# A change to a kernel

A Trainium2 kernel in Tile. Each change is traced through the code before it is run; then its result is given, and at the end why.

## The reference

~~~python
import numpy as np
def setup_inputs():
    batch = 8
    seq_len = 2048
    n_heads = 8
    d_head = 64
    return {
        "x": np.random.randn(batch, seq_len, n_heads, d_head).astype(np.float32),
        "cos": np.random.randn(seq_len, d_head // 2).astype(np.float32),
        "sin": np.random.randn(seq_len, d_head // 2).astype(np.float32),
    }
def reference(x: np.ndarray, cos: np.ndarray, sin: np.ndarray) -> np.ndarray:
    x1 = x[..., : x.shape[-1] // 2]
    x2 = x[..., x.shape[-1] // 2 :]
    cos = cos[None, :, None, :]
    sin = sin[None, :, None, :]
    out1 = x1 * cos - x2 * sin
    out2 = x1 * sin + x2 * cos
    return np.concatenate([out1, out2], axis=-1)
import numpy as _np_drawn
_drawn = setup_inputs
def setup_inputs():
    _np_drawn.random.seed(90595198)
    return _drawn()
~~~

## The kernel

This version passes the check below.

~~~python
import dataclasses
from contextlib import ExitStack
import concourse.bass as bass
import concourse.tile as tile
from concourse import bass_utils, mybir
from concourse._compat import with_exitstack
@with_exitstack
def kernel_body(
    ctx: ExitStack,
    tc: tile.TileContext,
    x: bass.AP,
    cos: bass.AP,
    sin: bass.AP,
    out: bass.AP,
):
    nc = tc.nc
    keep = tc.keep_in_program_order
    f32 = mybir.dt.float32
    PSUM = bass.MemoryType.PSUM
    B, S, H, D = x.shape
    Dh = D // 2
    P = 128
    HD = H * D
    R = S // P
    ROW = R * HD
    UNIT = 4 * HD
    NBUF = 5
    C = 512
    last = B - 1
    xv = x.rearrange("b (q r) h d -> b q (r h d)", q=P)
    ov = out.rearrange("b (q r) h d -> b q (r h d)", q=P)
    cos_src = cos.rearrange("(q r) d -> q r d", q=P)
    sin_src = sin.rearrange("(q r) d -> q r d", q=P)
    const_pool = ctx.enter_context(tc.tile_pool(name="const", bufs=1))
    tab_pool = ctx.enter_context(tc.tile_pool(name="tab", bufs=1, space=PSUM))
    oa_pool = ctx.enter_context(tc.tile_pool(name="oa", bufs=1, space=PSUM))
    ob_pool = ctx.enter_context(tc.tile_pool(name="ob", bufs=1, space=PSUM))
    t1_pool = ctx.enter_context(tc.tile_pool(name="t1p", bufs=2))
    t2_pool = ctx.enter_context(tc.tile_pool(name="t2p", bufs=3))
    xpool = ctx.enter_context(tc.tile_pool(name="xpool", bufs=NBUF))
    cos_sb = const_pool.tile([P, R, Dh], f32, tag="cb")
    sin_sb = const_pool.tile([P, R, Dh], f32, tag="sb")
    eye = const_pool.tile([P, P], f32, tag="eye")
    neye = const_pool.tile([P, P], f32, tag="neye")
    cos_ps = tab_pool.tile([P, R, Dh], f32, tag="cp")
    sin_ps = tab_pool.tile([P, R, Dh], f32, tag="sp")
    xts = {}
    def spans(sizes):
        lo = 0
        for n in sizes:
            yield lo, n
            lo += n
    def load(b):
        xt = xpool.tile([P, ROW], f32, tag="xt", name=f"xt{b}")
        for lo, n in spans([UNIT, UNIT, 2 * UNIT] if b == 0 else [ROW]):
            keep(nc.sync.dma_start(out=xt[:, lo : lo + n], in_=xv[b, :, lo : lo + n]))
            if b == 0 and lo == 0:
                keep(nc.sync.dma_start(out=cos_sb, in_=cos_src))
        xts[b] = xt
    def store(b, lo, n):
        queue = nc.sync if b == last else nc.scalar
        lo, n = lo * HD, n * HD
        keep(queue.dma_start(out=ov[b, :, lo : lo + n], in_=xts[b][:, lo : lo + n]))
    keep(nc.scalar.dma_start(out=sin_sb, in_=sin_src))
    for b in range(NBUF):
        load(b)
    keep(nc.gpsimd.memset(eye, 0.0))
    keep(
        nc.gpsimd.affine_select(
            out=eye,
            in_=eye,
            compare_op=mybir.AluOpType.not_equal,
            fill=1.0,
            base=0,
            pattern=[[-1, P]],
            channel_multiplier=1,
        )
    )
    keep(nc.scalar.mul(neye, eye, -1.0))
    keep(nc.scalar.copy(sin_ps, sin_sb))
    keep(nc.vector.tensor_copy(cos_ps, cos_sb))
    def tiles(b):
        if b == 0:
            return [2, 2, 4, 4, 4], "DCDCD"
        if b == last:
            return [4, 4, 4, 2, 2], "CDCDC"
        return [4, 4, 4, 4], "CDDD"
    def drains(b):
        if b == 0:
            return [2, 2, 2, 2, 4, 4], "BABAAA"
        if b == last:
            return [4, 2, 2, 2, 2, 2, 2], "ABABABA"
        return [4, 2, 4, 2, 4], "ABABA"
    def shares(b):
        if b == 0:
            return [4] * 4
        if b == last:
            return [8, 4, 4]
        return [R]
    def products(b, r0, nr, kind):
        n = nr * HD
        xk = xts[b][:, r0 * HD : r0 * HD + n].rearrange("p (r k d) -> p r k d", r=nr, d=Dh)
        def rep(a):
            a = a[:, r0 : r0 + nr, :]
            return dataclasses.replace(a, ap=[a.ap[0][:], a.ap[1][:], [0, 2 * H], a.ap[-1][:]])
        t1 = t1_pool.tile([P, n], f32, tag="t1")
        t2 = t2_pool.tile([P, n], f32, tag="t2")
        t1k = t1.rearrange("p (r k d) -> p r k d", r=nr, d=Dh)
        t2k = t2.rearrange("p (r k d) -> p r k d", r=nr, d=Dh)
        if kind == "D":
            keep(nc.gpsimd.tensor_mul(out=t2k, in0=xk, in1=rep(sin_sb)))
        keep(nc.vector.tensor_mul(out=t1k, in0=xk, in1=rep(cos_ps)))
        if kind == "C":
            keep(nc.vector.tensor_mul(out=t2k, in0=xk, in1=rep(sin_ps)))
        return t1, t2
    PAIR = 2 * H
    def drain(b, r0, nr, which, parts):
        n = nr * HD
        if which == "A":
            o = oa_pool.tile([P, n], f32, tag="oa")
        else:
            o = ob_pool.tile([P, n], f32, tag="ob")
        for r in range(r0, r0 + nr, 2):
            lo, t1, t2 = next(p for p in parts if p[0] <= r < p[0] + p[1].shape[-1] // HD)
            gs = slice((r - lo) * H, (r - lo) * H + PAIR)
            t1u = t1.rearrange("p (g u d) -> p g u d", u=2, d=Dh)
            t2u = t2.rearrange("p (g u d) -> p g u d", u=2, d=Dh)
            for u in range(2):
                at = u * (n // 2) + (r - r0) // 2 * C
                oc = o[:, at : at + C]
                nc.tensor.matmul(oc, eye, t1u[:, gs, u, :], start=True, stop=False)
                nc.tensor.matmul(
                    oc, eye if u else neye, t2u[:, gs, 1 - u, :], start=False, stop=True
                )
        xu = xts[b][:, r0 * HD : r0 * HD + n].rearrange("p (g u d) -> p u g d", u=2, d=Dh)
        keep(nc.scalar.copy(xu, o.rearrange("p (u g d) -> p u g d", u=2, d=Dh)))
    for b in range(B):
        sizes, kinds = tiles(b)
        pending = [(lo, n, w) for (lo, n), w in zip(spans(drains(b)[0]), drains(b)[1])]
        outs = list(spans(shares(b)))
        parts = []
        for (r0, nr), kind in zip(spans(sizes), kinds):
            parts.append((r0, *products(b, r0, nr, kind)))
            while pending and pending[0][0] + pending[0][1] <= r0 + nr:
                lo, n, which = pending.pop(0)
                drain(b, lo, n, which, parts)
                while outs and sum(outs[0]) <= lo + n:
                    store(b, *outs.pop(0))
        if b + NBUF <= last:
            load(b + NBUF)
_INS = ['x', 'cos', 'sin']
_OUTS = [((8, 2048, 8, 64), 'float32')]
def kernel(**inputs):
    import numpy as _np
    import concourse.bacc as _bacc
    import concourse.tile as _tile
    from concourse import mybir as _mybir
    from concourse.bass_utils import run_bass_kernel_spmd as _run
    nc = _bacc.Bacc("TRN2", target_bir_lowering=False, num_devices=1)
    arrays, args = {}, []
    for name in _INS:
        a = _np.ascontiguousarray(inputs[name])
        if a.dtype.kind in "iu":
            a = a.astype(_np.int64)
        arrays[f"in_{name}_dram"] = a
        args.append(nc.dram_tensor(f"in_{name}_dram", a.shape, _mybir.dt.from_np(a.dtype), kind="ExternalInput").ap())
    for i, (shape, dtype) in enumerate(_OUTS):
        dt = _mybir.dt.from_np(_np.dtype(dtype))
        args.append(nc.dram_tensor(f"out_{i}_dram", shape, dt, kind="ExternalOutput").ap())
    with _tile.TileContext(nc) as tc:
        kernel_body(tc, *args)
    r = _run(nc, [arrays], core_ids=[0])
    got = tuple(r.results[0][f"out_{i}_dram"] for i in range(len(_OUTS)))
    return got[0]
~~~

## The check

Each version is built for the chip and then run in the instruction-level simulator with its race detector on. The run must end, and the outputs must be finite and agree with the reference within bounds. A version can fail by a data race, a semaphore race, a deadlock, NaN or inf, wrong values, a read of memory that it has not written, or a refusal by the build. The simulator fills memory that was never written with NaN and refuses most reads of bytes that still belong to an earlier tile. Tile gives a tile its slot at its first write; tiles of one tag take their slots in the order in which the code first writes them, while other ready work may be reordered; a deadlock over slots is found when the kernel is built. The race detector takes semaphore waits and drains, with what follows from them, as order. Queue order serves between TensorE's matmuls and transposes, except in the row-tile case below; on another engine it does not order a compute instruction's write after an earlier compute instruction's read, whatever the distance. It also counts as data races, when nothing orders them, two engines on one PSUM bank and 32-partition quadrant, reads included; two matmuls from different row tiles of one tiling mode into one bank and quadrant; and two Pool instructions in which different Q7 cores both read or both write the same 16 partitions, the cores being counted from each operand's start partition. A wait on an engine's compute instruction covers its earlier compute instructions. Most reads of SBUF or PSUM bytes last written under another tensor's name are refused, padding included.

## Change 1, to the kernel above

~~~diff
--- before.py
+++ after.py
@@ -31,41 +31,67 @@
     ov = out.rearrange("b (q r) h d -> b q (r h d)", q=P)
     cos_src = cos.rearrange("(q r) d -> q r d", q=P)
     sin_src = sin.rearrange("(q r) d -> q r d", q=P)
-    const_pool = ctx.enter_context(tc.tile_pool(name="const", bufs=1))
-    tab_pool = ctx.enter_context(tc.tile_pool(name="tab", bufs=1, space=PSUM))
-    oa_pool = ctx.enter_context(tc.tile_pool(name="oa", bufs=1, space=PSUM))
-    ob_pool = ctx.enter_context(tc.tile_pool(name="ob", bufs=1, space=PSUM))
-    t1_pool = ctx.enter_context(tc.tile_pool(name="t1p", bufs=2))
-    t2_pool = ctx.enter_context(tc.tile_pool(name="t2p", bufs=3))
-    xpool = ctx.enter_context(tc.tile_pool(name="xpool", bufs=NBUF))
-    cos_sb = const_pool.tile([P, R, Dh], f32, tag="cb")
-    sin_sb = const_pool.tile([P, R, Dh], f32, tag="sb")
-    eye = const_pool.tile([P, P], f32, tag="eye")
-    neye = const_pool.tile([P, P], f32, tag="neye")
-    cos_ps = tab_pool.tile([P, R, Dh], f32, tag="cp")
-    sin_ps = tab_pool.tile([P, R, Dh], f32, tag="sp")
-    xts = {}
-    def spans(sizes):
-        lo = 0
-        for n in sizes:
-            yield lo, n
-            lo += n
+    pool = ctx.enter_context(tc.tile_pool(name="sb", bufs=1))
+    psum = ctx.enter_context(tc.tile_pool(name="ps", bufs=1, space=PSUM))
+    def sb(name, shape):
+        return pool.tile([P] + shape, f32, tag=name, name=name)
+    cos_sb = sb("cos_sb", [R, Dh])
+    sin_sb = sb("sin_sb", [R, Dh])
+    sgn = sb("sgn", [R, 2, Dh])
+    eye = sb("eye", [P])
+    xts = [sb(f"xt{i}", [ROW]) for i in range(NBUF)]
+    t2s = {"b4": sb("t2b4", [4 * HD]), "b2": sb("t2b2", [2 * HD])}
+    t2s["a0"] = sb("t2a0", [5 * HD])
+    t2s["a1"] = sb("t2a1", [5 * HD])
+    t1 = psum.tile([P, 5 * HD], f32, tag="t1", name="t1")
+    cos_ps = psum.tile([P, R, Dh], f32, tag="cp", name="cos_ps")
+    o = psum.tile([P, 2 * C], f32, tag="o", name="o")
+    class Count:
+        def __init__(self, name):
+            self.sem = nc.alloc_semaphore(name)
+            self.n = 0
+        def by(self, ins, n=1):
+            ins.then_inc(self.sem, n)
+            self.n += n
+            return self.n
+    def wait(engine, count, n):
+        engine.wait_ge(count.sem, n)
+    crit = tc.tile_critical(no_gpsimd_drain=True)
+    crit.__enter__()
+    dve, prod, mm, act = (Count(n) for n in ("dve", "prod", "mm", "act"))
+    pair = {"a0": Count("pair0"), "a1": Count("pair1")}
+    landed = {}
+    stored = {}
+    free = {k: None for k in t2s}
+    t1_read = None
     def load(b):
-        xt = xpool.tile([P, ROW], f32, tag="xt", name=f"xt{b}")
-        for lo, n in spans([UNIT, UNIT, 2 * UNIT] if b == 0 else [ROW]):
-            keep(nc.sync.dma_start(out=xt[:, lo : lo + n], in_=xv[b, :, lo : lo + n]))
+        parts = [(0, 4), (4, 4), (8, 8)] if b == 0 else [(0, R)]
+        if b >= NBUF:
+            for s in stored[b - NBUF]:
+                wait(nc.sync, s, 16)
+        for lo, n in parts:
+            s = Count(f"ld{b}_{lo}")
+            cols = slice(lo * HD, (lo + n) * HD)
+            s.by(nc.sync.dma_start(out=xts[b % NBUF][:, cols], in_=xv[b, :, cols]), 16)
+            for r in range(lo, lo + n):
+                landed[(b, r)] = s
             if b == 0 and lo == 0:
-                keep(nc.sync.dma_start(out=cos_sb, in_=cos_src))
-        xts[b] = xt
-    def store(b, lo, n):
-        queue = nc.sync if b == last else nc.scalar
-        lo, n = lo * HD, n * HD
-        keep(queue.dma_start(out=ov[b, :, lo : lo + n], in_=xts[b][:, lo : lo + n]))
-    keep(nc.scalar.dma_start(out=sin_sb, in_=sin_src))
+                cos_in.by(nc.sync.dma_start(out=cos_sb, in_=cos_src), 16)
+    def store(b, lo, n, needs):
+        engine = nc.sync if b == last else nc.scalar
+        for count, v in needs:
+            wait(engine, count, v)
+        s = Count(f"st{b}_{lo}")
+        cols = slice(lo * HD, (lo + n) * HD)
+        s.by(engine.dma_start(out=ov[b, :, cols], in_=xts[b % NBUF][:, cols]), 16)
+        stored.setdefault(b, []).append(s)
+    cos_in, sin_in = Count("cos_in"), Count("sin_in")
+    sin_in.by(nc.scalar.dma_start(out=sin_sb, in_=sin_src), 16)
     for b in range(NBUF):
         load(b)
-    keep(nc.gpsimd.memset(eye, 0.0))
-    keep(
+    eye0 = prod.by(nc.gpsimd.memset(eye, 0.0))
+    wait(nc.gpsimd, prod, eye0)
+    eye_done = prod.by(
         nc.gpsimd.affine_select(
             out=eye,
             in_=eye,
@@ -76,78 +102,129 @@
             channel_multiplier=1,
         )
     )
-    keep(nc.scalar.mul(neye, eye, -1.0))
-    keep(nc.scalar.copy(sin_ps, sin_sb))
-    keep(nc.vector.tensor_copy(cos_ps, cos_sb))
-    def tiles(b):
+    wait(nc.scalar, sin_in, 16)
+    nsin_done = act.by(nc.scalar.mul(sgn[:, :, 0, :], sin_sb, -1.0))
+    psin_done = act.by(nc.scalar.copy(sgn[:, :, 1, :], sin_sb))
+    wait(nc.vector, cos_in, 16)
+    cos_done = dve.by(nc.vector.tensor_copy(cos_ps, cos_sb))
+    def repeat(table, n):
+        dims = [table.ap[0][:], table.ap[1][:], [0, n]] + [d[:] for d in table.ap[2:]]
+        return dataclasses.replace(table, ap=dims)
+    def region(b, lo, n):
+        return xts[b % NBUF][:, lo * HD : (lo + n) * HD]
+    waited = set()
+    seen = set()
+    def sines(b, lo, n, buf):
+        xt = region(b, lo, n)
+        t2 = t2s[buf][:, : n * HD]
+        if free[buf]:
+            wait(nc.gpsimd, *free[buf])
+        if landed[(b, lo)] not in waited:
+            waited.add(landed[(b, lo)])
+            wait(nc.gpsimd, landed[(b, lo)], 16)
+        count = pair.get(buf, prod)
+        if b == 0 and lo == 0:
+            xu = xt.rearrange("p (g u d) -> p g u d", u=2, d=Dh)
+            tu = t2.rearrange("p (g u d) -> p g u d", u=2, d=Dh)
+            for u, tab in ((1, sin_sb), (0, sgn[:, :, 0, :])):
+                wait(nc.gpsimd, *((act, nsin_done) if u == 0 else (sin_in, 16)))
+                done = count.by(
+                    nc.gpsimd.tensor_mul(
+                        out=tu[:, :, u, :].rearrange("p (r h) d -> p r h d", h=H),
+                        in0=xu[:, :, 1 - u, :].rearrange("p (r h) d -> p r h d", h=H),
+                        in1=repeat(tab[:, lo : lo + n, :], H),
+                    )
+                )
+            wait(nc.gpsimd, act, psin_done)
+            return done
+        x5 = xt.rearrange("p (r h u d) -> p r h u d", r=n, h=H, u=2)
+        swapped = dataclasses.replace(
+            x5, offset=x5.offset + Dh, ap=[d[:] for d in x5.ap[:3]] + [[-Dh, 2], x5.ap[4][:]]
+        )
+        return count.by(
+            nc.gpsimd.tensor_mul(
+                out=t2.rearrange("p (r h u d) -> p r h u d", r=n, h=H, u=2),
+                in0=swapped,
+                in1=repeat(sgn[:, lo : lo + n], H),
+            )
+        )
+    def cosines(out, b, lo, n):
+        return nc.vector.tensor_mul(
+            out=out.rearrange("p (r k d) -> p r k d", r=n, d=Dh),
+            in0=region(b, lo, n).rearrange("p (r k d) -> p r k d", r=n, d=Dh),
+            in1=repeat(cos_ps[:, lo : lo + n, :], 2 * H),
+        )
+    def on_vector(b, lo, n, buf):
+        nonlocal t1_read
+        sines(b, lo, n, buf)
+        if landed[(b, lo)] not in seen:
+            seen.add(landed[(b, lo)])
+            wait(nc.vector, landed[(b, lo)], 16)
+        wait(nc.vector, dve, t1_read or cos_done)
+        both = pair[buf].by(cosines(t1[:, : n * HD], b, lo, n))
+        wait(nc.vector, pair[buf], both)
+        t1_read = dve.by(
+            nc.vector.tensor_add(
+                out=region(b, lo, n), in0=t1[:, : n * HD], in1=t2s[buf][:, : n * HD]
+            )
+        )
+        free[buf] = (dve, t1_read)
+        return dve, t1_read
+    copied = None
+    def on_tensor(b, lo, n, buf):
+        nonlocal copied
+        made = sines(b, lo, n, buf)
+        wait(nc.vector, prod, made)
+        seen.add(landed[(b, lo)])
+        ready = dve.by(cosines(region(b, lo, n), b, lo, n))
+        xt = region(b, lo, n)
+        t2 = t2s[buf]
+        wait(nc.tensor, dve, ready)
+        for j in range(0, n, 2):
+            if copied:
+                wait(nc.tensor, act, copied)
+            for k in range(2):
+                cs = slice((j + k) * HD, (j + k + 1) * HD)
+                oc = o[:, k * C : (k + 1) * C]
+                nc.tensor.matmul(oc, eye, xt[:, cs], start=True, stop=False)
+                ins = nc.tensor.matmul(oc, eye, t2[:, cs], start=False, stop=True)
+            summed = mm.by(ins)
+            wait(nc.scalar, mm, summed)
+            copied = act.by(nc.scalar.copy(xt[:, j * HD : (j + 2) * HD], o))
+        free[buf] = (mm, summed)
+        return act, copied
+    wait(nc.tensor, prod, eye_done)
+    for b in range(B):
         if b == 0:
-            return [2, 2, 4, 4, 4], "DCDCD"
-        if b == last:
-            return [4, 4, 4, 2, 2], "CDCDC"
-        return [4, 4, 4, 4], "CDDD"
-    def drains(b):
-        if b == 0:
-            return [2, 2, 2, 2, 4, 4], "BABAAA"
-        if b == last:
-            return [4, 2, 2, 2, 2, 2, 2], "ABABABA"
-        return [4, 2, 4, 2, 4], "ABABA"
-    def shares(b):
-        if b == 0:
-            return [4] * 4
-        if b == last:
-            return [8, 4, 4]
-        return [R]
-    def products(b, r0, nr, kind):
-        n = nr * HD
-        xk = xts[b][:, r0 * HD : r0 * HD + n].rearrange("p (r k d) -> p r k d", r=nr, d=Dh)
-        def rep(a):
-            a = a[:, r0 : r0 + nr, :]
-            return dataclasses.replace(a, ap=[a.ap[0][:], a.ap[1][:], [0, 2 * H], a.ap[-1][:]])
-        t1 = t1_pool.tile([P, n], f32, tag="t1")
-        t2 = t2_pool.tile([P, n], f32, tag="t2")
-        t1k = t1.rearrange("p (r k d) -> p r k d", r=nr, d=Dh)
-        t2k = t2.rearrange("p (r k d) -> p r k d", r=nr, d=Dh)
-        if kind == "D":
-            keep(nc.gpsimd.tensor_mul(out=t2k, in0=xk, in1=rep(sin_sb)))
-        keep(nc.vector.tensor_mul(out=t1k, in0=xk, in1=rep(cos_ps)))
-        if kind == "C":
-            keep(nc.vector.tensor_mul(out=t2k, in0=xk, in1=rep(sin_ps)))
-        return t1, t2
-    PAIR = 2 * H
-    def drain(b, r0, nr, which, parts):
-        n = nr * HD
-        if which == "A":
-            o = oa_pool.tile([P, n], f32, tag="oa")
+            plan = [("V", 0, 4, "a0"), ("T", 4, 4, "b4"), ("V", 8, 4, "a1"), ("V", 12, 4, "a0")]
+            shares = [(0, 4), (4, 4), (8, 4), (12, 4)]
+        elif b == last:
+            plan = [("T", 0, 4, "b4"), ("V", 4, 4, "a0"), ("V", 8, 4, "a1"), ("V", 12, 4, "a0")]
+            shares = [(0, 8), (8, 4), (12, 4)]
         else:
-            o = ob_pool.tile([P, n], f32, tag="ob")
-        for r in range(r0, r0 + nr, 2):
-            lo, t1, t2 = next(p for p in parts if p[0] <= r < p[0] + p[1].shape[-1] // HD)
-            gs = slice((r - lo) * H, (r - lo) * H + PAIR)
-            t1u = t1.rearrange("p (g u d) -> p g u d", u=2, d=Dh)
-            t2u = t2.rearrange("p (g u d) -> p g u d", u=2, d=Dh)
-            for u in range(2):
-                at = u * (n // 2) + (r - r0) // 2 * C
-                oc = o[:, at : at + C]
-                nc.tensor.matmul(oc, eye, t1u[:, gs, u, :], start=True, stop=False)
-                nc.tensor.matmul(
-                    oc, eye if u else neye, t2u[:, gs, 1 - u, :], start=False, stop=True
-                )
-        xu = xts[b][:, r0 * HD : r0 * HD + n].rearrange("p (g u d) -> p u g d", u=2, d=Dh)
-        keep(nc.scalar.copy(xu, o.rearrange("p (u g d) -> p u g d", u=2, d=Dh)))
-    for b in range(B):
-        sizes, kinds = tiles(b)
-        pending = [(lo, n, w) for (lo, n), w in zip(spans(drains(b)[0]), drains(b)[1])]
-        outs = list(spans(shares(b)))
-        parts = []
-        for (r0, nr), kind in zip(spans(sizes), kinds):
-            parts.append((r0, *products(b, r0, nr, kind)))
-            while pending and pending[0][0] + pending[0][1] <= r0 + nr:
-                lo, n, which = pending.pop(0)
-                drain(b, lo, n, which, parts)
-                while outs and sum(outs[0]) <= lo + n:
-                    store(b, *outs.pop(0))
+            plan = [("T", 0, 4, "b4"), ("V", 4, 5, "a0"), ("T", 9, 2, "b2"), ("V", 11, 5, "a1")]
+            shares = [(0, R)]
+        done = []
+        for kind, lo, n, buf in plan:
+            done.append((lo, n) + (on_vector if kind == "V" else on_tensor)(b, lo, n, buf))
+            while shares and sum(shares[0]) <= lo + n:
+                s0, sn = shares.pop(0)
+                needs = {}
+                for d0, dn, count, v in done:
+                    if s0 <= d0 < s0 + sn:
+                        needs[count] = max(v, needs.get(count, 0))
+                if b == last and not shares:
+                    final = (s0, sn)
+                    crit_needs = needs
+                else:
+                    store(b, s0, sn, needs.items())
         if b + NBUF <= last:
             load(b + NBUF)
+    store(last, *final, crit_needs.items())
+    for b in range(last + 1 - NBUF, B):
+        for s in stored[b]:
+            wait(nc.sync, s, 16)
+    crit.__exit__(None, None, None)
 _INS = ['x', 'cos', 'sin']
 _OUTS = [((8, 2048, 8, 64), 'float32')]
 def kernel(**inputs):
~~~

### Trace

1. The diff in order.
- Pools: all pools become `sb` and `ps` with one tag per tile. The new tiles are `sgn`, five `xts`, four `t2s`, and in PSUM `t1` and `o`, beside `cos_ps`.
- `Count`, `wait`, `tile_critical`: hand-made semaphores replace Tile's own.
- `load`/`store`: one semaphore per DMA, with slots `b % NBUF`.
- Setup: `eye`, `sgn`, `cos_ps` with waits.
- `sines`, `cosines`, `on_vector`, `on_tensor`: the products and the two ways of summing.
- Main loop: `plan`, `shares`, a deferred last store, closing waits.

2. Space. PSUM: `t1` is 5*512*4 = 10240 bytes, five banks; `cos_ps` is 2048, one bank; `o` is 4096, two banks. That makes eight, exactly the number the Trainium skill gives in its PSUM page. SBUF per partition: 5*32768 = 163840, plus 2048+2048+4096+512, plus 8192+4096+10240+10240, gives 205312. The usable figure of about 208 KiB is 212992, and the old version used 209920. It fits.

3. Arithmetic. `sgn[:, :, 0, :]` is -sin and `sgn[:, :, 1, :]` is sin. `swapped` starts Dh later with step -32 count 2, so u=0 reads x2 and u=1 reads x1. Hence t2 is (-x2 sin, x1 sin), and x*cos added to it gives both reference halves. In the first tile, `((1, sin_sb), (0, sgn[:, :, 0, :]))` with `1 - u` gives the same. The lowest address of `swapped` is the region's start, so it stays in bounds.

4. Operand shapes. Is the Pool product with free dims r, h, u, d legal? `swapped` has r step 512 and h step 64 with count 8, so r and h form one run of step 64: three free dims. `repeat(sgn[:, lo : lo + n], H)` has [64,n],[0,8],[32,2],[1,32], whose last two form one run of 64: three again. The output is contiguous. Every operand can be expressed in three dims, but whether the builder folds them is not printed. All are SBUF, so Pool touches no PSUM. VectorE has one PSUM input in `cosines` (`cos_ps`) and one in the add (`t1`).

5. Setup order. `wait(nc.gpsimd, prod, eye0)` separates memset from `affine_select`, and `wait(nc.tensor, prod, eye_done)` with value 2 covers `eye`. ScalarE waits `sin_in` 16 before making `sgn`, act 1 and 2. Pool waits `sin_in`, act 1, and then act 2 after the first tile, before any full `sgn` read. `cos_ps` is written under dve 1, and the first consumer is `on_vector` with `t1_read or cos_done`, so dve 1 is waited for.

6. Can different increments meet a wait on `pair`? First use, b=0: Pool adds two, VectorE one; `both` is 3, the sum of all increments so far. Could a later Pool increment stand in for the missing one? The next use of a0 begins with `wait(nc.gpsimd, *free[buf])`, on the dve value of an add which itself waited for 3. Thus Pool cannot run ahead. Afterwards each use adds two: a0 at lo=12 reaches 5. In b=1, a0 at lo=4 again waits for the previous add. VectorE's own next increment follows a dve wait. The other counts have one incrementing engine each: `prod` Pool, `dve` VectorE, `mm` TensorE, `act` ScalarE. Every DMA has its own semaphore waited to 16, so no two transfers share a count.

7. `on_vector` memory. For b=1, lo=4, n=5: Pool reads x rows 4–8 and writes `t2s["a0"]`; VectorE writes `t1` after `wait(nc.vector, dve, t1_read or cos_done)`, which closes the write-after-read and write-after-write on `t1`. The add overwrites x only after `both`, so both readers are finished. The add frees a0 through dve. Nothing but VectorE touches the banks of `t1` and `cos_ps`.

8. `on_tensor` memory. For b=0, lo=4: Pool waits `ld0_4` and writes b4. VectorE waits `prod` at `made`, so Pool's reads are finished and, transitively, the load has landed before the in-place `cosines`. Marking `seen` without a direct wait is therefore sound. TensorE waits `ready`, which carries Pool's t2 with it. Is `o` reused too early? At j=2 `wait(nc.tensor, act, copied)` precedes the matmuls, while ScalarE waits `mm` at `summed`. Only the last of four matmuls increments, but matmuls complete in program order per the Trainium skill's TensorE page. The two k groups use separate banks, so one `start=True` does not clear the other's bits. The copy writes columns that later j do not read. b4 and b2 are reused after `wait(nc.gpsimd, *free[buf])` on `mm`.

9. Stores and slot reuse. A middle batch ends with share (0,16): `needs` holds the largest act (rows 0–3, 9–10) and dve (rows 4–8, 11–15). Plan rows 4+5+2+5 make 16. For the last batch, share (0,8) takes act from rows 0–3 and dve from rows 4–7. `load(5)` waits all four stores of batch 0; `load(6)` and `load(7)` wait one each. Other readers of the slot finished before those stores. Pool then waits the new `landed`, since `waited` is keyed by the new object.

10. Is there a cycle? Every `wait` names a value produced by an instruction earlier in the code, and each engine issues in that order. ScalarE's first `store` in batch 0 waits dve, which needs only earlier work, ScalarE's own `nsin_done` included. SP's loads wait only earlier stores. The last store, deferred past the loop, still gets its saved `crit_needs`. The closing waits cover batches 3–7, while batches 0–2 were waited by loads. No cycle appears.

11. First accesses under each name: `xts` are filled by DMA; `t2s` by Pool before any read, and only `n * HD` columns are read; `t1` and `o` by `cosines` and `start=True` matmuls. All Pool instructions start at partition 0, so cores keep their own partitions.

12. Weighing. The riskiest new access is the in-place overwrite of x and the reuse of t2, closed by the `both` wait and the `free` waits. The remaining doubt is whether the builder accepts the four-free-dim Pool product, whose operands all fold to three. The forecast is a pass.

Verdict before the run: it passes the check (chance of passing: 84 in 100).

### Result

The version passed the check.

## Why change 1 passed

A near version failed with a data race:

~~~text
RaceCondition: Single-core race (core 0)
READ(xt0_65) without proper synchronization with prior op WRITE(xt0_65) that updates ld0_8 to 16, but this READ only waited on ld0_8 >= 0. The prior op is SDMA packets on HWDGE queue of SP (qSPDynamicHW) engines 0,1,2,3,4,5,6,7,8,9,10,11,12,13,14,15 (#3 on engine 0).
Prior Instruction I-83 :  SP DMACopy out=[dt.float32@xt0_65_set+4096:[[8192, 128], [1, 4096]]] in=[dt.float32@in_x_dram_set+4096:[[8192, 128], [1, 4096]]] queue=qSPDynamicHW mode=Copy oob_is_err=True cce_op=AluOpType.bypass single_packet=False ant_dge_precooked=True  update:S[ld0_8]+=16
[cut]
~~~

From that version to this one:

~~~diff
--- before.py
+++ after.py
@@ -114,4 +114,5 @@
         return xts[b % NBUF][:, lo * HD : (lo + n) * HD]
     waited = set()
+    seen = set()
     def sines(b, lo, n, buf):
         xt = region(b, lo, n)
@@ -157,9 +158,8 @@
         nonlocal t1_read
         sines(b, lo, n, buf)
-        if t1_read:
-            wait(nc.vector, dve, t1_read)
-        else:
+        if landed[(b, lo)] not in seen:
+            seen.add(landed[(b, lo)])
             wait(nc.vector, landed[(b, lo)], 16)
-            wait(nc.vector, dve, cos_done)
+        wait(nc.vector, dve, t1_read or cos_done)
         both = pair[buf].by(cosines(t1[:, : n * HD], b, lo, n))
         wait(nc.vector, pair[buf], both)
@@ -176,4 +176,5 @@
         made = sines(b, lo, n, buf)
         wait(nc.vector, prod, made)
+        seen.add(landed[(b, lo)])
         ready = dve.by(cosines(region(b, lo, n), b, lo, n))
         xt = region(b, lo, n)
~~~

The easiest place to break is VectorE's first read of a freshly loaded slice in `on_vector`. `cosines` reads x before `wait(nc.vector, pair[buf], both)`, so Pool's own wait for the load cannot protect that read.

Here `if landed[(b, lo)] not in seen:` adds `wait(nc.vector, landed[(b, lo)], 16)`. Batch 0 has three load semaphores: lo=0 and lo=8 each take the direct wait, and lo=12 shares `ld0_8`, already seen. For lo=4, and for later batches (one semaphore each, a "T" entry first), `on_tensor` waits `prod` at `made`. Pool had waited for the load before that product, so `seen.add` is sound.

The near version waited for the load only while `t1_read` was unset. At ("V", 8, 4, "a1") `t1_read` was already set, so VectorE waited only on `dve`. The message fits: the DMA at element offset 4096 = 8*512 updates `ld0_8`, and the read had waited for it only to 0. The reader is cut off; it is likely VectorE's `cosines` at lo=8. The deciding rule comes from the message and the check: a read of loaded data must be ordered after the load's write, here by a wait, direct or carried through another semaphore.

On a chip. No chip run of this version is shown, and a pass in the simulator leaves that open.

The trace in hindsight. The forecast was right. Step 8 came nearest to the deciding point: it showed that `seen.add` in `on_tensor` rests on Pool's wait carried through `prod`. The trace never tested the direct wait in `on_vector`, though: step 7 starts at `dve` and `both`, and step 9 mentions only Pool's wait on the new `landed`. So the read that the near version got wrong, VectorE at lo=8, was left unchecked, and step 12 named the in-place overwrite and t2 reuse as riskiest. Step 4 rested on unprinted builder behaviour for the four-dim Pool product; the pass settles that the build accepts it.

To carry over. When Tile's waits are replaced by hand-made semaphores, check for every engine and every separately loaded slice that a load wait, direct or carried through another semaphore, comes before that engine's first read. A wait skipped because of an unrelated state, such as an earlier use of a scratch buffer, can miss a new slice.
